# Reordering of the odd layer's closing stage: turning the residual back to rows, final RMS norm and output stores

A Trainium2 kernel in raw Bass, reviewed for correctness before it was run.

## The reference

~~~python
import math
import jax, jax.numpy as jnp
from jax import lax
import numpy as np
D_MODEL = 1024
BATCH = 1
SEQ = 512
DEPTH = 2
EXPAND = 2
D_INNER = EXPAND * D_MODEL
HEAD_DIM = 64
ROPE_THETA = 500000.0
ROPE_DIM = HEAD_DIM // 4
BLOCK = 128
EPS = 1e-6
DA_WIDTH = D_INNER // 2
DA_VDIM = 2 * HEAD_DIM
DA_HEADS = DA_WIDTH // DA_VDIM
HG_WIDTH = D_INNER - DA_WIDTH
HG_EXPAND = 128
HG_HEADS = HG_WIDTH // HG_EXPAND
HG_CHUNK = 64
SW_HEADS = D_INNER // HEAD_DIM
SW_KV_HEADS = SW_HEADS // 8
SW_WINDOW = 128
N_EVEN = (DEPTH + 1) // 2
N_ODD = DEPTH // 2
EVEN_SIZES = (DA_WIDTH, DA_WIDTH, DA_WIDTH, DA_WIDTH,
              HG_WIDTH, HG_WIDTH, HG_WIDTH, HG_WIDTH, HG_WIDTH)
ODD_SIZES = (D_INNER, SW_KV_HEADS * HEAD_DIM, SW_KV_HEADS * HEAD_DIM, D_INNER)
EVEN_IN = sum(EVEN_SIZES)
ODD_IN = sum(ODD_SIZES)
kernel_name = "hybrid_diffattn_hgrn2_swa_encoder"
def rmsnorm(x, w):
    xf = x.astype(jnp.float32)
    y = xf * lax.rsqrt(jnp.mean(xf * xf, axis=-1, keepdims=True) + EPS)
    return (y * w.astype(jnp.float32)).astype(x.dtype)
def split_cols(t, sizes):
    idx = [int(v) for v in np.cumsum(sizes)[:-1]]
    return jnp.split(t, idx, axis=-1)
def rope_tables(seq):
    inv = ROPE_THETA ** (-jnp.arange(0, ROPE_DIM, 2, dtype=jnp.float32) / ROPE_DIM)
    ang = jnp.arange(seq, dtype=jnp.float32)[:, None] * inv[None, :]
    return jnp.cos(ang), jnp.sin(ang)
def partial_rope(x, cos, sin):
    c = cos[None, :, None, :].astype(x.dtype)
    s = sin[None, :, None, :].astype(x.dtype)
    x1 = x[..., :ROPE_DIM // 2]
    x2 = x[..., ROPE_DIM // 2:ROPE_DIM]
    return jnp.concatenate([x1 * c - x2 * s, x2 * c + x1 * s, x[..., ROPE_DIM:]], axis=-1)
def differential_attention(q, k, v, lam_p, lam_init, subln_w, cos, sin):
    B, S, _ = q.shape
    H = DA_HEADS
    n = S // BLOCK
    q = partial_rope(q.reshape(B, S, 2 * H, HEAD_DIM), cos, sin).reshape(B, S, H, 2, HEAD_DIM)
    k = partial_rope(k.reshape(B, S, 2 * H, HEAD_DIM), cos, sin).reshape(B, S, H, 2, HEAD_DIM)
    v = v.reshape(B, S, H, DA_VDIM)
    lp = lam_p.astype(jnp.float32)
    lam = jnp.exp(jnp.sum(lp[0] * lp[1])) - jnp.exp(jnp.sum(lp[2] * lp[3])) + lam_init
    scale = HEAD_DIM ** -0.5
    qb = q.reshape(B, n, BLOCK, H, 2, HEAD_DIM).transpose(1, 0, 2, 3, 4, 5)
    def one_block(qx):
        s = jnp.einsum('bqhcd,bkhcd->bhcqk', qx, k, preferred_element_type=jnp.float32) * scale
        p = jax.nn.softmax(s, axis=-1)
        a = p[:, :, 0] - lam * p[:, :, 1]
        return jnp.einsum('bhqk,bkhv->bqhv', a.astype(v.dtype), v)
    o = lax.map(one_block, qb).transpose(1, 0, 2, 3, 4).reshape(B, S, H, DA_VDIM)
    o = rmsnorm(o, subln_w) * (1.0 - lam_init)
    return o.reshape(B, S, DA_WIDTH)
def hgrn2_chunk_scan(q, log_f, k, v):
    B, S, H, dk = q.shape
    dv = v.shape[-1]
    C = HG_CHUNK
    n = S // C
    def to_chunks(t):
        return t.reshape(B, n, C, H, t.shape[-1]).transpose(1, 0, 3, 2, 4)
    qc, gc, kc, vc = to_chunks(q), to_chunks(log_f), to_chunks(k), to_chunks(v)
    G = jnp.cumsum(gc, axis=3)
    tril = jnp.tril(jnp.ones((C, C), dtype=bool))[None, None, :, :, None]
    def step(state, xs):
        qb, Gb, kb, vb = xs
        diff = Gb[:, :, :, None, :] - Gb[:, :, None, :, :]
        decay = jnp.exp(jnp.where(tril, diff, -jnp.inf))
        A = jnp.einsum('bhtd,bhsd,bhtsd->bhts', qb, kb, decay)
        o = jnp.einsum('bhts,bhsv->bhtv', A, vb)
        o = o + jnp.einsum('bhtd,bhdv->bhtv', qb * jnp.exp(Gb), state)
        g_last = Gb[:, :, -1]
        k_dec = kb * jnp.exp(g_last[:, :, None, :] - Gb)
        new_state = jnp.exp(g_last)[..., None] * state + jnp.einsum('bhsd,bhsv->bhdv', k_dec, vb)
        return new_state, o
    s0 = jnp.zeros((B, H, dk, dv), jnp.float32)
    _, o = lax.scan(step, s0, (qc, G, kc, vc))
    return o.transpose(1, 0, 3, 2, 4).reshape(B, S, H, dv)
def hgrn2_bidirectional(q, f_fwd, f_bwd, i, lb, norm_w):
    B, S, _ = q.shape
    shp = (B, S, HG_HEADS, HG_EXPAND)
    qf = jax.nn.silu(q.astype(jnp.float32)).reshape(shp)
    vf = i.astype(jnp.float32).reshape(shp)
    def gates(z, lb_d):
        z = z.astype(jnp.float32).reshape(shp)
        lb_d = lb_d.reshape(HG_HEADS, HG_EXPAND)
        log_f = jnp.logaddexp(jnp.log(lb_d), jnp.log1p(-lb_d) + jax.nn.log_sigmoid(z))
        key = (1.0 - lb_d) * jax.nn.sigmoid(-z)
        return log_f, key
    lf_f, k_f = gates(f_fwd, lb[0])
    o_f = hgrn2_chunk_scan(qf, lf_f, k_f, vf)
    lf_b, k_b = gates(f_bwd, lb[1])
    rev = lambda t: jnp.flip(t, axis=1)
    o_b = rev(hgrn2_chunk_scan(rev(qf), rev(lf_b), rev(k_b), rev(vf)))
    o = rmsnorm(o_f + o_b, norm_w)
    return o.reshape(B, S, HG_WIDTH).astype(q.dtype)
def window_gqa_with_sink(q, k, v, sink, cos, sin):
    B, S, _ = q.shape
    Hkv = SW_KV_HEADS
    G = SW_HEADS // Hkv
    n = S // BLOCK
    q = partial_rope(q.reshape(B, S, SW_HEADS, HEAD_DIM), cos, sin)
    k = partial_rope(k.reshape(B, S, Hkv, HEAD_DIM), cos, sin)
    v = v.reshape(B, S, Hkv, HEAD_DIM)
    def banded(t):
        tp = jnp.pad(t, ((0, 0), (BLOCK, BLOCK), (0, 0), (0, 0))).reshape(B, n + 2, BLOCK, Hkv, HEAD_DIM)
        band = jnp.concatenate([tp[:, :-2], tp[:, 1:-1], tp[:, 2:]], axis=2)
        return band.transpose(1, 0, 2, 3, 4)
    qb = q.reshape(B, n, BLOCK, Hkv, G, HEAD_DIM).transpose(1, 0, 2, 3, 4, 5)
    kb, vb = banded(k), banded(v)
    sink_g = sink.astype(jnp.float32).reshape(Hkv, G)[None, :, :, None, None]
    q_idx = jnp.arange(BLOCK)[:, None]
    k_off = jnp.arange(3 * BLOCK)[None, :] - BLOCK
    in_window = jnp.abs(k_off - q_idx) <= SW_WINDOW
    scale = HEAD_DIM ** -0.5
    def one_block(args):
        blk, qx, kx, vx = args
        s = jnp.einsum('bqhgd,bkhd->bhgqk', qx, kx, preferred_element_type=jnp.float32) * scale
        key_pos = blk * BLOCK + k_off
        valid = in_window & (key_pos >= 0) & (key_pos < S)
        s = jnp.where(valid, s, -jnp.inf)
        m = jnp.maximum(jnp.max(s, axis=-1, keepdims=True), sink_g)
        p = jnp.exp(s - m)
        p = p / (jnp.sum(p, axis=-1, keepdims=True) + jnp.exp(sink_g - m))
        return jnp.einsum('bhgqk,bkhd->bqhgd', p.astype(vx.dtype), vx)
    o = lax.map(one_block, (jnp.arange(n), qb, kb, vb))
    return o.transpose(1, 0, 2, 3, 4, 5).reshape(B, S, SW_HEADS * HEAD_DIM)
def even_layer(x, norm_w, w_in, w_out, lam_p, lam_init, subln_w, hg_norm_w, lb, cos, sin):
    h = rmsnorm(x, norm_w)
    proj = jnp.einsum('bsd,de->bse', h, w_in)
    qa, ka, va, ga, qh, ffw, fbw, ih, gh = split_cols(proj, EVEN_SIZES)
    oa = differential_attention(qa, ka, va, lam_p, lam_init, subln_w, cos, sin) * jax.nn.silu(ga)
    ob = hgrn2_bidirectional(qh, ffw, fbw, ih, lb, hg_norm_w) * jax.nn.silu(gh)
    return jnp.einsum('bse,ed->bsd', jnp.concatenate([oa, ob], axis=-1), w_out)
def odd_layer(x, norm_w, w_in, w_out, sink, cos, sin):
    h = rmsnorm(x, norm_w)
    proj = jnp.einsum('bsd,de->bse', h, w_in)
    qc, kc, vc, gc = split_cols(proj, ODD_SIZES)
    oc = window_gqa_with_sink(qc, kc, vc, sink, cos, sin) * jax.nn.silu(gc)
    return jnp.einsum('bse,ed->bsd', oc, w_out)
def setup_inputs(seed: int = 0) -> dict:
    key = jax.random.key(seed)
    ks = jax.random.split(key, 16)
    f32 = jnp.float32
    nrm = lambda k, shp, sc: jax.random.normal(k, shp, f32) * sc
    return {
        "x": nrm(ks[0], (BATCH, SEQ, D_MODEL), 1.0),
        "norm_even": 1.0 + nrm(ks[1], (N_EVEN, D_MODEL), 0.02),
        "w_in_even": nrm(ks[2], (N_EVEN, D_MODEL, EVEN_IN), D_MODEL ** -0.5),
        "lambda_qk": nrm(ks[3], (N_EVEN, 4, HEAD_DIM), 0.1),
        "subln_w": 1.0 + nrm(ks[4], (N_EVEN, DA_VDIM), 0.02),
        "hgrn_norm_w": 1.0 + nrm(ks[5], (N_EVEN, HG_EXPAND), 0.02),
        "hgrn_lb_logits": nrm(ks[6], (2, N_EVEN, HG_WIDTH), 0.5),
        "w_out_even": nrm(ks[7], (N_EVEN, D_INNER, D_MODEL), D_INNER ** -0.5),
        "norm_odd": 1.0 + nrm(ks[8], (N_ODD, D_MODEL), 0.02),
        "w_in_odd": nrm(ks[9], (N_ODD, D_MODEL, ODD_IN), D_MODEL ** -0.5),
        "sink_logits": nrm(ks[10], (N_ODD, SW_HEADS), 0.5),
        "w_out_odd": nrm(ks[11], (N_ODD, D_INNER, D_MODEL), D_INNER ** -0.5),
        "final_norm": 1.0 + nrm(ks[12], (D_MODEL,), 0.02),
    }
def reference(x, norm_even, w_in_even, lambda_qk, subln_w, hgrn_norm_w, hgrn_lb_logits,
              w_out_even, norm_odd, w_in_odd, sink_logits, w_out_odd, final_norm):
    S = x.shape[1]
    cos, sin = rope_tables(S)
    lb_cum = jnp.cumsum(jax.nn.softmax(hgrn_lb_logits.astype(jnp.float32), axis=1), axis=1)
    lb_all = lb_cum - lb_cum[:, :1]
    for layer in range(DEPTH):
        j = layer // 2
        if layer % 2 == 0:
            lam_init = 0.8 - 0.6 * math.exp(-0.3 * layer)
            x = x + even_layer(x, norm_even[j], w_in_even[j], w_out_even[j], lambda_qk[j],
                               lam_init, subln_w[j], hgrn_norm_w[j], lb_all[:, j], cos, sin)
        else:
            x = x + odd_layer(x, norm_odd[j], w_in_odd[j], w_out_odd[j], sink_logits[j], cos, sin)
    return rmsnorm(x, final_norm)
_drawn_inputs = setup_inputs
def setup_inputs(seed=0):
    import zlib
    import numpy as np
    out = dict(_drawn_inputs(seed))
    spreads = {}
    factors = {'norm_even': 3.165,
     'lambda_qk': 8.0,
     'subln_w': 8.0,
     'hgrn_norm_w': 6.455,
     'norm_odd': 8.0,
     'sink_logits': 8.0,
     'final_norm': 2.893}
    for name, (base, spread) in spreads.items():
        noise = np.random.default_rng([zlib.crc32(name.encode()), seed]).standard_normal(out[name].shape)
        drawn = base * np.exp(spread * noise) if base else spread * noise
        out[name] = __import__('jax').numpy.asarray(drawn.astype(out[name].dtype))
    for name, factor in factors.items():
        out[name] = (out[name] * factor).astype(out[name].dtype)
    return out
~~~

## The kernel before

This version passed the check below.

Parts that the change does not touch are left out, as marked.

~~~python
from contextlib import ExitStack
import numpy as np
import concourse.bass as bass
from concourse import mybir
ALU = mybir.AluOpType
ACT = mybir.ActivationFunctionType
AX_X = mybir.AxisListType.X
F32 = mybir.dt.float32
F32R = mybir.dt.float32r
BF16 = mybir.dt.bfloat16
U8 = mybir.dt.uint8
P = 128
SEQ = 512
DM = 1024
KT = DM // P
DI = 2 * DM
HD = 64
ROPE = HD // 4
NC = SEQ // P
HEADS = 8
PAIRS = 16
LEVELS = 7
ORDER = (6, 5, 0, 1, 2, 3, 4)
LP = P + 1
WARM = 9
ODD_FIRST = (DI, DI + 2 * P, 0)
SCALE = HD ** -0.5
LAM_INIT = 0.8 - 0.6 * 1.0
EPS = 1e-6
MASKED = -1e30
EXP_LOG = "natural_log_exp_and_others"
DMA = 16
SWAP = list(range(ROPE // 2, ROPE)) + list(range(ROPE // 2)) + list(range(ROPE, 32))
# ... lines 34 to 42 left out
class Bank:
    def __init__(self, nc, ctx, name, per=0, lead=0, tensor=None):
        self.t = ctx.enter_context(nc.psum_tensor(f"bank_{name}", [P, SEQ], F32)) if tensor is None else tensor
        self.full = Count(ctx.enter_context(nc.semaphore(f"{name}_full")), per, lead)
        self.free = Count(ctx.enter_context(nc.semaphore(f"{name}_free")), per, lead)
# ... lines 48 to 53 left out
class Root:
    def __init__(self, nc, ctx, name, xT, ones, eps, squares, rstd):
        sem = lambda s: Count(ctx.enter_context(nc.semaphore(f"{name}_{s}")))
# ... lines 57 to 80 left out
class Unscaled:
    def __init__(self, nc, ctx, name, xT, w, hH, hL):
        sem = lambda s: Count(ctx.enter_context(nc.semaphore(f"{name}_{s}")))
        self.high, self.low = map(sem, ("high", "low"))
        self.xT, self.w, self.hH, self.hL = xT, w, hH, hL
    def split_high(self, act, k, of=None):
        of = self.xT[:, k] if of is None else of
        act.activation(self.hH[:, k], of, ACT.Copy, scale=self.w[:, k:k + 1]).then_inc(self.high.sem, 1)
    def split_low(self, dve, k, of=None):
        of = self.xT[:, k] if of is None else of
        dve.wait_ge(self.high.sem, self.high.at(0, k + 1))
        dve.scalar_tensor_tensor(out=self.hL[:, k], in0=of, scalar=self.w[:, k:k + 1],
                                 in1=self.hH[:, k].bitcast(F32), op0=ALU.mult,
                                 op1=ALU.subtract).then_inc(self.low.sem, 1)
class Handover:
    def __init__(self, nc, ctx, xT, wn, ones, eps, rstd):
        self.hH = ctx.enter_context(nc.sbuf_tensor("hH", [P, KT, SEQ], F32R))
        self.hL = ctx.enter_context(nc.sbuf_tensor("hL", [P, KT, SEQ], F32R))
        tensors = [ctx.enter_context(nc.psum_tensor(f"bank_proj{b}", [P, SEQ], F32)) for b in range(2)]
        self.tensors = tensors
        self.PB = [Bank(nc, ctx, "odd_proj0", 6, 2, tensors[0]), Bank(nc, ctx, "odd_proj1", 2, 3, tensors[1])]
        self.raw = Unscaled(nc, ctx, "unscaled", xT, wn[:, 1], self.hH, self.hL)
        self.rms = Root(nc, ctx, "rms_next", xT, ones, eps, None, rstd)
        self.w_landed = [Count(ctx.enter_context(nc.semaphore(f"odd_weights{i}_landed")), 1,
                               (1, 1, 2, 1)[i], DMA) for i in range(4)]
        self.rope_landed = Count(ctx.enter_context(nc.semaphore("rope_again_landed")), unit=DMA)
        self.third_high, self.third_low = (Count(ctx.enter_context(nc.semaphore(f"third_weights_{part}")))
# ... lines 108 to 114 left out
def even_layer(nc, w_raw, w_hi, w_lo, wn, rstd, xT, eye, ones, rope, eps, x, w_in, w_out, norm, lam, subln, hgw,
               rope_d, levels_d, eye_d, w_in_next, norm_next, over):
    with ExitStack() as ctx:
        sb = lambda name, shape, dt=F32: ctx.enter_context(nc.sbuf_tensor(name, shape, dt))
        sem = lambda name, *a, **k: Count(ctx.enter_context(nc.semaphore(name)), *a, **k)
# ... lines 120 to 160 left out
        PB = [Bank(nc, ctx, f"proj{b}", 3, 1, (*over.tensors, None)[b]) for b in range(3)]
        S = [Bank(nc, ctx, "score0", 10, 0), Bank(nc, ctx, "score1", 10, 0)]
        O, W = Bank(nc, ctx, "out", 6, -4), Bank(nc, ctx, "wide", 4, -3)
        T = Bank(nc, ctx, "turn", 8, 0)
        XB = [S[0], S[1], T, O, W, PB[2], S[0], S[1]]
        KEPT = (1, 2, 5, 3, 4)
# ... lines 167 to 206 left out
        SECTION = {1: 5, 2: 6, 3: 7, 4: 4, 5: 8, 6: 3, 7: 0, 8: 1, 9: 2}
# ... lines 208 to 228 left out
        LATE = {4: (PB[0], 3), 5: (PB[1], 3), 6: (PB[2], 3), 7: (W, 3)}
        LAST = {0: (S[0], 1), 1: (S[1], 1), 2: (PB[2], 4), 3: (T, 1), 4: (W, 0), 5: (O, 0), 6: (S[0], 2), 7: (S[1], 2)}
# ... lines 231 to 909 left out
        def _(dve):
# ... lines 911 to 940 left out
            def last_lambda():
# ... lines 942 to 944 left out
                dve.wait_ge(lam_steps.sem, lam_steps.at(0, 4))
                dve.tensor_scalar(lam_t, lam_t, LAM_INIT, None, ALU.add).then_inc(lam_steps.sem, 1)
                dve.wait_ge(lam_steps.sem, lam_steps.at(0, 5))
                dve.wait_ge(ready.sem, ready.at(0, 6))
# ... lines 949 to 1018 left out
            def rotate(h, n):
# ... lines 1020 to 1034 left out
                if n == 7:
                    dve.tensor_scalar(parts[:, 0], turned[:, 0], SCALE, None, ALU.mult).then_inc(roped.sem, 1)
                    dve.wait_ge(roped.sem, roped.at(h, i + 4))
                    dve.scalar_tensor_tensor(out=parts[:, 1], in0=turned[:, 0], scalar=SCALE,
# ... lines 1039 to 1338 left out
def odd_layer(nc, w_raw, w_hi, w_lo, rstd, xT, eye, rope, eps, w_in, w_out, norm_out, sink_d, band_d, out, over):
    with ExitStack() as ctx:
        sb = lambda name, shape, dt=F32: ctx.enter_context(nc.sbuf_tensor(name, shape, dt))
        sem = lambda name, *a, **k: Count(ctx.enter_context(nc.semaphore(name)), *a, **k)
        SLOTS = 4
# ... lines 1344 to 1363 left out
        sink, neg_sink = sb("sink", [P, 2 * PAIRS]), sb("neg_sink", [P, 2 * PAIRS])
        row_squares, row_rstd = sb("row_squares", [P, NC, 2]), sb("row_rstd", [P, NC])
        band = sb("band", [P, 3 * P])
        lowest = sb("lowest", [P, 2, 2])
        w_final = soft[:, :, :].rearrange("p a t -> p (a t)")
        rows = [w[:, :, :].rearrange("p k c -> p (k c)") for w in w_raw]
        swapped = vt[:].rearrange("p (t q) -> p t q", q=P)
        neg_max = small[:, 16:32]
        row_sum, weight = small[:, 32:48], small[:, 48:64]
        PB = over.PB
        S = [Bank(nc, ctx, f"odd_score{a}", 8) for a in range(2)]
        T = [Bank(nc, ctx, f"odd_turn{a}", 8, a) for a in range(2)]
        O, W = Bank(nc, ctx, "odd_out", 4), Bank(nc, ctx, "odd_wide", 6, -5)
# ... lines 1377 to 1398 left out
        pair_high, pair_low = sem("pair_y_high"), sem("pair_y_low")
        row_turned, row_squared, row_rooted = ([sem(f"pair{p}_rows_{what}") for p in range(2)]
                                               for what in ("turned", "squared", "rooted"))
        row_weighted = sem("rows_weighted")
        kept_vector, kept_scalar = sem("rows_kept_vector"), sem("rows_kept_scalar")
        final_landed, stores = sem("final_norm_landed", unit=DMA), sem("stored", unit=DMA)
        ROWS = {(0, 0): (S[0], 10), (1, 0): (S[1], 10), (0, 1): (W, 10), (1, 1): (O, 5),
                (2, 0): (T[0], 10), (3, 0): (PB[0], 7), (2, 1): (T[1], 10), (3, 1): (PB[1], 4)}
        ADDED = {(0, 0): ((O, 4), (S[0], 9)), (0, 1): ((S[1], 9), (W, 9)),
                 (1, 0): ((PB[0], 6), (T[0], 9)), (1, 1): ((T[1], 9), (PB[1], 3))}
        TWO = {(0, 0): (O, 4), (0, 2): (S[0], 9), (0, 4): (S[1], 9), (0, 6): (W, 9),
# ... lines 1410 to 1437 left out
        def _(sp):
# ... lines 1439 to 1464 left out
                    for i in range(2):
                        sp.dma_start(qs[HD * i:HD * i + HD, half, c, :].bitcast(F32),
                                     parts[HD * c:HD * c + HD, i, :].bitcast(F32)).then_inc(q_moved.sem, DMA)
            def move_k(g, roped_to):
                sp.wait_ge(roped.sem, roped.at(0, roped_to))
                for c in range(2):
                    to = ks[:, (2 * g + c) * 2 * SEQ:(2 * g + c + 1) * 2 * SEQ].rearrange("p (i t) -> p i t", i=2)
                    for i in range(2):
                        sp.dma_start(to[HD * i:HD * i + HD].bitcast(F32),
                                     parts[HD * c:HD * c + HD, :, :].bitcast(F32)).then_inc(k_moved.sem, DMA)
            load(0, 1)
            sp.dma_start(sink[:], sink_d.broadcast_to([P, 2 * PAIRS])).then_inc(landed.sem, DMA)
            sp.dma_start(band[:], band_d).then_inc(landed.sem, DMA)
            move_k(0, -10)
            move_q(0, 0, -5)
            load(0, 2)
            load(0, 3)
            move_k(1, 0)
            def iteration(h, zeroth, last):
                for n in (4,) if zeroth else (3, 4):
                    if last:
                        load_last(n - 3)
                    else:
                        load(h, n)
                if S[1].full.due(h, 0):
                    sp.wait_ge(S[1].full.sem, S[1].full.at(h, 0))
                sp.sem_inc(load_go.sem, 1)
                move_q(h, 1, 5)
                if not last:
                    load(h, 5)
                    load(h, 6)
                    load_out(h, 0)
                    load_out(h, 1)
                    sp.wait_ge(S[1].full.sem, S[1].full.at(h, tile_use(0, 3)))
                    sp.sem_inc(load_go.sem, 1)
                    move_q(h, 0, 10)
            iteration(0, True, False)
            with sp.Fori(1, HEADS - 1) as h:
                iteration(h, False, False)
            iteration(HEADS - 1, False, True)
            sp.dma_start(w_final, norm_out.broadcast_to([P, DM])).then_inc(final_landed.sem, DMA)
            for t, scalar_n, vector_n in ((0, 0, 2), (1, 1, 3)):
                if scalar_n:
                    sp.wait_ge(kept_scalar.sem, kept_scalar.at(0, scalar_n))
                sp.wait_ge(kept_vector.sem, kept_vector.at(0, vector_n))
                sp.dma_start(out[t * P:(t + 1) * P, :], rows[t]).then_inc(stores.sem, DMA)
            for t, i, kept, n in ((2, 0, kept_scalar, 2), (2, 1, kept_vector, 4), (3, 1, kept_vector, 5)):
                sp.wait_ge(kept.sem, kept.at(0, n))
                sp.dma_start(out[t * P:(t + 1) * P, i * SEQ:(i + 1) * SEQ],
                             rows[t][:, i * SEQ:(i + 1) * SEQ]).then_inc(stores.sem, DMA)
            sp.wait_ge(stores.sem, stores.at(0, 6))
        @block.tensor
        def _(pe):
            def proj(h, n, first=0, end=KT):
                bank, use = bank_of(h, n)
                if first == 0:
                    if n == -3:
                        pe.wait_ge(over.third_low.sem, over.third_low.at(0, 1))
                    else:
                        pe.wait_ge(w_low.sem, w_low.at(h, n))
                    if bank.free.due(h, use - 1):
                        pe.wait_ge(bank.free.sem, bank.free.at(h, use - 1))
                s = slot(n)
                for k in range(first, end):
                    mm = split_product(pe, bank[:], w_hi[s][:, k], w_lo[s][:, k], hH[:, k], hL[:, k],
                                       k == 0, k == KT - 1)
                if end == KT:
                    mm.then_inc(bank.full.sem, through(h, n))
            def scores(h, half, t):
                lo, n = window(t)
                if t == 0:
                    pe.wait_ge(q_moved.sem, q_moved.at(h, 4 * half))
                for a in range(2):
                    if S[a].free.due(h, tile_use(half, t) - 1):
                        pe.wait_ge(S[a].free.sem, S[a].free.at(h, tile_use(half, t) - 1))
                    at, query = S[a][:, 0:n * P], qs[:, half, a, t * P:(t + 1) * P]
                    for part in range(2):
                        keys = ks[:, bass.ds((2 * key_head(h, half) + part) * SEQ + lo * P, n * P)]
                        mm = pe.matmul(at, query, keys, start=part == 0, stop=part == 1)
                    mm.then_inc(S[a].full.sem, 1)
            def turns(h, half, t):
                _, n = window(t)
                for a in range(2):
                    use = tile_use(half, t)
                    pe.wait_ge(softened[a].sem, softened[a].at(h, tile_use(half, t)))
                    if T[a].free.due(h, use - 1):
                        pe.wait_ge(T[a].free.sem, T[a].free.at(h, use - 1))
                    for j in range(n):
                        mm = pe.transpose(T[a][:, j * P:(j + 1) * P], probs[:, t % 2, a, j * P:(j + 1) * P], eye[:])
                    mm.then_inc(T[a].full.sem, 1)
            def values(h, half, t, group):
                lo, n = window(t)
# ... lines 1557 to 1678 left out
            def open_two(p, j, halves=(0, 1)):
# ... lines 1680 to 1682 left out
                for i in halves:
                    split_product(pe, bank[:, pair(i)], w_hi[slot(3)][:, j + i], w_lo[slot(3)][:, j + i],
                                  parts[:, 0, pair(p)], parts[:, 1, pair(p)], i == 0, False)
            def close_two(p, j):
                bank, use = TWO[p, j]
                pe.wait_ge(pair_low.sem, pair_low.at(0, p + 1))
# ... lines 1689 to 1709 left out
            def turn_pair_weight(p):
# ... lines 1711 to 1715 left out
                mm.then_inc(W.full.sem, 1)
            def turn_back(t, i):
                bank, use = ROWS[t, i]
                pe.wait_ge(bank.free.sem, bank.free.at(HEADS - 1, use - 1))
                for k in range(4):
                    added_bank, added_use = ADDED[t // 2, i][k // 2]
                    pe.wait_ge(added_bank.free.sem, added_bank.free.at(HEADS - 1, added_use))
                    mm = pe.transpose(bank[:, k * P:(k + 1) * P], xT[:, 4 * i + k, t * P:(t + 1) * P], eye[:])
                mm.then_inc(row_turned[t // 2].sem, 1)
            first_head()
            with pe.Fori(1, HEADS // 2) as h:
                iteration(h, 0, 0)
            iteration(HEADS // 2, 1, 0)
            with pe.Fori(HEADS // 2 + 1, HEADS - 1) as h:
                iteration(h, 1, 1)
            iteration(HEADS - 1, 1, 1, last=True)
            turns(HEADS - 1, 0, 3)
            scores(HEADS - 1, 1, 0)
            late_tile(4, W, 4)
            late_tile(5, PB[0], 4)
            values(HEADS - 1, 0, 3, 1)
            turns(HEADS - 1, 1, 0)
            scores(HEADS - 1, 1, 1)
            turn_weight(HEADS - 1, 0, 5)
            late_tile(6, PB[0], 5)
            values(HEADS - 1, 1, 0, 1)
            turns(HEADS - 1, 1, 1)
            scores(HEADS - 1, 1, 2)
            late_tile(7, W, 6)
            values(HEADS - 1, 1, 1, 1)
            add_first_part(6, PB[0])
            add_first_part(7, W)
            turns(HEADS - 1, 1, 2)
            scores(HEADS - 1, 1, 3)
            open_two(1, 0)
            turn_pair_weight(0)
            open_two(0, 2, (0,))
            last_values(2)
            turns(HEADS - 1, 1, 3)
            open_two(0, 2, (1,))
            open_two(0, 4)
            last_values(3)
            open_two(0, 0)
            turn_pair_weight(1)
            close_two(0, 0)
            close_two(0, 2)
            close_two(0, 4)
            close_two(0, 6)
            open_two(1, 2)
            open_two(1, 4)
            turn_back(0, 0)
            turn_back(1, 0)
            close_two(1, 0)
            close_two(1, 2)
            turn_back(0, 1)
            turn_back(1, 1)
            close_two(1, 4)
            turn_back(2, 0)
            turn_back(3, 0)
            close_two(1, 6)
            turn_back(2, 1)
            turn_back(3, 1)
        @block.scalar
        def _(act):
            def high(h, n):
                s = slot(n)
                act.wait_ge(w_in_sem[s].sem, w_in_sem[s].at(h, (n + 2) // SLOTS))
                if n != 1:
                    bank, use = bank_of(h, n - (SLOTS if n > 1 else 3))
                    act.wait_ge(bank.full.sem, bank.full.at(h, use))
                act.activation(w_hi[s][:], w_raw[s][:], ACT.Copy).then_inc(w_high.sem, 1)
            def high_out(h, m):
                act.wait_ge(o_in[m].sem, o_in[m].at(h, 1))
                act.wait_ge(W.full.sem, W.full.at(h, 6))
                act.activation(o_hi[:, m], o_raw[:, m], ACT.Copy).then_inc(o_high.sem, 1)
            def soft_max(h, half, t):
                _, n = window(t)
                for a in range(2):
                    i = 8 * half + 2 * t + a
                    at = probs[:, t % 2, a, 0:n * P]
                    act.wait_ge(S[a].free.sem, S[a].free.at(h, tile_use(half, t)))
                    act.activation(at, at, ACT.Exp, bias=neg_max[:, i:i + 1], scale=-1.0,
                                   accum_out=row_sum[:, i:i + 1]).then_inc(softened[a].sem, 1)
            def high_turn(h, half, t):
                _, n = window(t)
                for a in range(2):
                    act.wait_ge(T[a].full.sem, T[a].full.at(h, tile_use(half, t)))
                    act.activation(probsT[:, 0, 0:n, a], chunked(T[a][:, 0:n * P]),
                                   ACT.Copy).then_inc(probs_high[a].sem, 1)
            def spread_weight(h, half):
                act.wait_ge(weighed.sem, weighed.at(h, 2 * half + 2))
                act.activation(spread[:], weight[:, 8 * half:8 * half + 8].unsqueeze(2).broadcast_to([P, 2 * NC, HD]),
                               ACT.Copy).then_inc(spread_out.sem, 1)
            def swap_halves(h, half, i):
                act.wait_ge(O.full.sem, O.full.at(h, 2 * half + i + 1))
                by_head = O[:].rearrange("p (t a q) -> p t a q", t=2, a=2)
                act.activation(swapped[0:HD, 0:2], by_head[HD:P, :, 0], ACT.Copy).then_inc(swap.sem, 1)
                act.activation(swapped[HD:P, 0:2], by_head[0:HD, :, 1], ACT.Copy).then_inc(swap.sem, 1)
            def high_y(h, half):
                act.wait_ge(scaled_y.sem, scaled_y.at(h, half + 1))
                act.wait_ge(W.full.sem, W.full.at(h, 6))
# ... lines 1817 to 1905 left out
            def high_pair(p):
                act.wait_ge(W.free.sem, W.free.at(HEADS - 1, 7 + p))
                act.wait_ge(W.full.sem, W.full.at(HEADS - 1, 6))
                act.activation(y[:, 1, 0, pair(p)], gated[:, 1, pair(p)], ACT.Copy).then_inc(pair_high.sem, 1)
            def square_rows(p, ats):
                for n, (t, i) in ats:
                    act.wait_ge(row_turned[p].sem, row_turned[p].at(0, n))
                    act.activation(ks[:, (2 * t + i) * SEQ:(2 * t + i + 1) * SEQ], ROWS[t, i][0][:], ACT.Square,
                                   accum_out=row_squares[:, t, i:i + 1]).then_inc(row_squared[p].sem, 1)
            def root_rows(p):
                at = row_rstd[:, 2 * p:2 * p + 2]
                act.wait_ge(row_rooted[p].sem, row_rooted[p].at(0, 1))
                act.activation(at, at, ACT.Ln, bias=eps, scale=1.0 / DM).then_inc(row_rooted[p].sem, 1)
                act.wait_ge(row_rooted[p].sem, row_rooted[p].at(0, 2))
                act.activation(at, at, ACT.Exp, scale=-0.5).then_inc(row_rooted[p].sem, 1)
            def scale_weighted(t, i, n):
                at = rows[t][:, i * SEQ:(i + 1) * SEQ]
                act.wait_ge(row_rooted[t // 2].sem, row_rooted[t // 2].at(0, 3))
                act.wait_ge(row_weighted.sem, row_weighted.at(0, n))
                act.activation(at, at, ACT.Copy, scale=row_rstd[:, t:t + 1]).then_inc(kept_scalar.sem, 1)
            iteration(0, True, False)
            with act.Fori(1, HEADS - 1) as h:
                iteration(h, False, False)
            iteration(HEADS - 1, False, True)
            silu(HEADS - 1, 2, 1)
            act.preload_act_table_set(EXP_LOG)
            high_turn(HEADS - 1, 0, 3)
            soft_max(HEADS - 1, 1, 0)
            spread_weight(HEADS - 1, 0)
            swap_halves(HEADS - 1, 0, 1)
            high_turn(HEADS - 1, 1, 0)
            soft_max(HEADS - 1, 1, 1)
            exp_pair_sink(0)
            high_first_y()
            high_turn(HEADS - 1, 1, 1)
            soft_max(HEADS - 1, 1, 2)
            swap_halves(HEADS - 1, 1, 0)
            high_turn(HEADS - 1, 1, 2)
            spread_pair(0)
            soft_max(HEADS - 1, 1, 3)
            high_turn(HEADS - 1, 1, 3)
            exp_pair_sink(1)
            high_pair(0)
            spread_pair(1)
            swap_last()
            high_pair(1)
            square_rows(0, ((1, (0, 0)), (2, (1, 0)), (3, (0, 1)), (4, (1, 1))))
            root_rows(0)
            square_rows(1, ((1, (2, 0)), (2, (3, 0))))
            scale_weighted(1, 1, 4)
            square_rows(1, ((3, (2, 1)), (4, (3, 1))))
            root_rows(1)
            scale_weighted(2, 0, 5)
            scale_weighted(3, 0, 6)
            act.wait_ge(kept_scalar.sem, kept_scalar.at(0, 3))
            act.dma_start(out[3 * P:4 * P, 0:SEQ], rows[3][:, 0:SEQ]).then_inc(stores.sem, DMA)
        @block.vector
        def _(dve):
            def scale_rope():
                dve.wait_ge(over.rope_landed.sem, over.rope_landed.at(0, 1))
                for i in range(2):
                    dve.tensor_tensor(rope[:, i], rope[:, i], rstd[:], ALU.mult).then_inc(rope_scaled.sem, 1)
                dve.wait_ge(rope_scaled.sem, rope_scaled.at(0, 2))
            def take_values(g):
                dve.wait_ge(PB[1].full.sem, PB[1].full.at(0, g - 2))
                if v_turned.due(0, g):
                    dve.wait_ge(v_turned.sem, v_turned.at(0, g))
                dve.tensor_tensor(vt[:], PB[1][:], rstd[:], ALU.mult).then_inc(PB[1].free.sem, 1)
            def scale_gate(h, n, half, weight_use=None):
                bank, use = bank_of(h, n)
                dve.wait_ge(bank.full.sem, bank.full.at(h, use))
                if weight_use is not None:
                    dve.wait_ge(W.free.sem, W.free.at(h, weight_use))
                dve.tensor_tensor(gate[:, half], bank[:], rstd[:], ALU.mult).then_inc(bank.free.sem, through(h, n))
            ROTATED = {-5: -15, -3: -10, -1: -5, 0: 0, 1: 0, 3: 5}
            def rotate(h, n):
                bank, use = bank_of(h, n)
                i = ROTATED[n]
                dve.wait_ge(bank.full.sem, bank.full.at(h, use))
                if roped.due(h, i):
                    dve.wait_ge(roped.sem, roped.at(h, i))
                dve.tensor_tensor(turned[:, 0], bank[:], rope[:, 0], ALU.mult).then_inc(roped.sem, 1)
                dve.stream_shuffle(turned[:, 1], bank[:], SWAP).then_inc(bank.free.sem, through(h, n))
                dve.wait_ge(bank.free.sem, bank.free.at(h, use))
                dve.tensor_tensor(turned[:, 1], turned[:, 1], rope[:, 1], ALU.mult).then_inc(roped.sem, 1)
                dve.wait_ge(roped.sem, roped.at(h, i + 2))
                dve.tensor_tensor(turned[:, 0], turned[:, 0], turned[:, 1], ALU.add).then_inc(roped.sem, 1)
            def part(h, n):
                i = ROTATED[n]
                dve.wait_ge(roped.sem, roped.at(h, i + 3))
                if n in (-3, 0):
                    dve.wait_ge(k_moved.sem, k_moved.at(0, 4 if n else 8))
                elif n == -1:
                    dve.wait_ge(q_moved.sem, q_moved.at(0, 0))
                elif n > 0:
                    dve.wait_ge(q_moved.sem, q_moved.at(h, 4 * (n // 2)))
# ... lines 2002 to 2089 left out
            dve.wait_ge(landed.sem, landed.at(0, 2))
            dve.tensor_scalar(neg_sink[:], sink[:], -1.0, None, ALU.mult).then_inc(ready.sem, 1)
            dve.wait_ge(ready.sem, ready.at(0, 1))
            rotate(0, -3)
# ... lines 2094 to 2209 left out
                sinks = sink[:, 2 * KT + 2 * (HEADS - 1):2 * KT + 2 * HEADS].unsqueeze(1).broadcast_to([P, 2, 2])
                by_tile = lambda ap: ap[:, 8 + 4 * p:12 + 4 * p].rearrange("p (t a) -> p t a", a=2)
                dve.tensor_tensor(by_tile(weight), by_tile(neg_max), sinks, ALU.add).then_inc(pair_shift.sem, 1)
            def weigh_pair(p):
                at = slice(8 + 4 * p, 12 + 4 * p)
                dve.wait_ge(pair_exp.sem, pair_exp.at(0, p + 1))
                for a in range(2):
                    dve.wait_ge(softened[a].sem, softened[a].at(HEADS - 1, tile_use(1, 2 * p + 1)))
                dve.tensor_tensor(weight[:, at], weight[:, at], row_sum[:, at], ALU.add).then_inc(pair_weighed.sem, 1)
                dve.wait_ge(pair_weighed.sem, pair_weighed.at(0, 2 * p + 1))
                dve.reciprocal(weight[:, at], weight[:, at]).then_inc(pair_weighed.sem, 1)
            def gate_pair(p):
                dve.wait_ge(PB[1].free.sem, PB[1].free.at(HEADS - 1, 1))
                dve.wait_ge(added.sem, added.at(HEADS - 1, 2 + p + 1))
                if p:
                    dve.wait_ge(PB[1].free.sem, PB[1].free.at(HEADS - 1, 2))
                else:
                    dve.wait_ge(O.free.sem, O.free.at(HEADS - 1, 3))
                dve.tensor_tensor(gated[:, 1, pair(p)], gate[:, 1, pair(p)], summed[:, pair(p)],
                                  ALU.mult).then_inc(pair_gated.sem, 1)
            def weight_pair(p):
                dve.wait_ge(W.full.sem, W.full.at(HEADS - 1, 7 + p))
                dve.wait_ge(pair_gated.sem, pair_gated.at(0, p + 1))
                dve.tensor_tensor(gated[:, 1, pair(p)], gated[:, 1, pair(p)], W[:, pair(p)],
                                  ALU.mult).then_inc(W.free.sem, 1)
            def low_pair(p):
                dve.wait_ge(pair_high.sem, pair_high.at(0, p + 1))
                dve.tensor_tensor(y[:, 1, 1, pair(p)], gated[:, 1, pair(p)], y[:, 1, 0, pair(p)].bitcast(F32),
                                  ALU.subtract).then_inc(pair_low.sem, 1)
            def add_two(p, j):
                bank, use = TWO[p, j]
                dve.wait_ge(bank.full.sem, bank.full.at(HEADS - 1, use))
                dve.tensor_tensor(xT[:, j:j + 2, pair(p)], xT[:, j:j + 2, pair(p)], chunked(bank[:], 2 * P),
                                  ALU.add).then_inc(bank.free.sem, 1)
            def sum_rows(p):
                at = slice(2 * p, 2 * p + 2)
                dve.wait_ge(row_squared[p].sem, row_squared[p].at(0, 4))
                dve.tensor_tensor(row_rstd[:, at], row_squares[:, at, 0], row_squares[:, at, 1],
                                  ALU.add).then_inc(row_rooted[p].sem, 1)
            def weight_rows(t, i, n):
                cols = slice(i * SEQ, (i + 1) * SEQ)
                dve.wait_ge(row_squared[t // 2].sem, row_squared[t // 2].at(0, n))
                dve.tensor_tensor(rows[t][:, cols], ROWS[t, i][0][:], w_final[:, cols],
                                  ALU.mult).then_inc(row_weighted.sem, 1)
            def scale_weighted(t, i, n):
                at = rows[t][:, i * SEQ:(i + 1) * SEQ]
                dve.wait_ge(row_rooted[0].sem, row_rooted[0].at(0, 3))
                dve.wait_ge(row_weighted.sem, row_weighted.at(0, n))
                dve.tensor_scalar(at, at, row_rstd[:, t:t + 1], None, ALU.mult).then_inc(kept_vector.sem, 1)
            def keep_rows(t, i):
                cols = slice(i * SEQ, (i + 1) * SEQ)
                dve.wait_ge(row_rooted[t // 2].sem, row_rooted[t // 2].at(0, 3))
                dve.scalar_tensor_tensor(out=rows[t][:, cols], in0=ROWS[t, i][0][:], scalar=row_rstd[:, t:t + 1],
                                         in1=w_final[:, cols], op0=ALU.mult, op1=ALU.mult).then_inc(kept_vector.sem, 1)
            iteration(0, True, False)
            with dve.Fori(1, HEADS - 1) as h:
                iteration(h, False, False)
            iteration(HEADS - 1, False, True)
            maxima(HEADS - 1, 1, 0)
            weigh(HEADS - 1, 0)
            low_turn(HEADS - 1, 0, 3)
            add_late(4, W, 4)
            add_late(5, PB[0], 4)
            add_halves(HEADS - 1, 0, 1)
            low_turn(HEADS - 1, 1, 0)
            maxima(HEADS - 1, 1, 1)
            shift_pair_sink(0)
            apply_weight(HEADS - 1, 0, 5)
            scale_y(HEADS - 1, 0, HEADS - 1, 5)
            low_first_y()
            low_turn(HEADS - 1, 1, 1)
            maxima(HEADS - 1, 1, 2)
            weigh_pair(0)
            add_late(6, PB[0], 5)
            add_late(7, W, 6)
            maxima(HEADS - 1, 1, 3)
            shift_pair_sink(1)
            low_turn(HEADS - 1, 1, 2)
            add_halves(HEADS - 1, 1, 0)
            gate_pair(0)
            low_turn(HEADS - 1, 1, 3)
            weight_pair(0)
            weigh_pair(1)
            low_pair(0)
            add_last_halves()
            gate_pair(1)
            weight_pair(1)
            add_two(0, 0)
            low_pair(1)
            add_two(0, 2)
            add_two(0, 4)
            add_two(0, 6)
            add_two(1, 0)
            dve.wait_ge(final_landed.sem, final_landed.at(0, 1))
            weight_rows(0, 0, 1)
            add_two(1, 2)
            weight_rows(1, 0, 2)
            weight_rows(0, 1, 3)
            sum_rows(0)
            add_two(1, 4)
            weight_rows(1, 1, 4)
            add_two(1, 6)
            weight_rows(2, 0, 1)
            weight_rows(3, 0, 2)
            scale_weighted(0, 0, 1)
            scale_weighted(0, 1, 3)
            sum_rows(1)
            scale_weighted(1, 0, 2)
            keep_rows(2, 1)
            keep_rows(3, 1)
def hybrid_encoder(nc, x, norm_even, w_in_even, lambda_qk, subln_w, hgrn_norm_w, w_out_even, norm_odd, w_in_odd,
                   sink_logits, w_out_odd, final_norm, rope_d, levels_d, eye_d, band_d, out):
    with ExitStack() as ctx:
        sb = lambda name, shape, dt=F32: ctx.enter_context(nc.sbuf_tensor(name, shape, dt))
        xT = sb("xT", [P, KT, SEQ])
        eye, ones, eps = sb("eye", [P, P]), sb("ones", [P, P]), sb("eps", [P, 1])
        rope = sb("rope", [P, 2, SEQ])
        rstd, wn = sb("rstd", [P, SEQ]), sb("wn", [P, 2, KT])
        w_raw = [sb(f"w_raw{i}", [P, KT, P]) for i in range(3)]
        w_hi, w_lo = ([sb(f"w_{part}{i}", [P, KT, P], F32R) for i in range(3)] for part in ("hi", "lo"))
        over = Handover(nc, ctx, xT, wn, ones[:], eps[:], rstd[:])
        even_layer(nc, w_raw, w_hi, w_lo, wn, rstd, xT, eye, ones[:], rope, eps[:], x, w_in_even,
                   w_out_even, norm_even, lambda_qk, subln_w,
                   hgrn_norm_w, rope_d, levels_d, eye_d, w_in_odd, norm_odd, over)
        odd_layer(nc, w_raw, w_hi, w_lo, rstd, xT, eye, rope, eps[:], w_in_odd, w_out_odd, final_norm, sink_logits,
                  band_d, out, over)
def constants():
    f32 = np.float32
    inv = f32(500000.0) ** (-np.arange(0, ROPE, 2, dtype=f32) / f32(ROPE))
    ang = np.arange(SEQ, dtype=f32)[None, :] * inv[:, None].astype(f32)
    cos, sin = np.cos(ang).astype(f32), np.sin(ang).astype(f32)
    rope = np.zeros((P, 2, SEQ), f32)
    rope[:, 0] = 1.0
    n = ROPE // 2
    for base in (0, HD):
        rope[base:base + n, 0] = rope[base + n:base + 2 * n, 0] = cos
        rope[base:base + n, 1] = -sin
        rope[base + n:base + 2 * n, 1] = sin
    i = np.arange(P)
    levels = np.stack([(i[:, None] >> l + 1 == i[None, :] >> l + 1) & (i[:, None] >> l != i[None, :] >> l)
                       for l in range(LEVELS)], 1).astype(f32)
    q, k = i[:, None], i[None, :]
    band = np.concatenate([np.where(k >= q, 0.0, MASKED), 0.0 * (q + k), np.where(k <= q, 0.0, MASKED)], 1).astype(f32)
    return {"rope": rope, "levels": levels, "eye": np.eye(P, dtype=f32), "band": band}
def kernel(x, norm_even, w_in_even, lambda_qk, subln_w, hgrn_norm_w, hgrn_lb_logits, w_out_even, norm_odd, w_in_odd,
           sink_logits, w_out_odd, final_norm):
    import concourse.bacc as bacc
    from concourse.bass_utils import run_bass_kernel_spmd as run
    x, w_in_even, w_out_even = np.asarray(x), np.asarray(w_in_even), np.asarray(w_out_even)
# ... lines 2359 to 2371 left out
    for name, a in arrays.items():
        feeds[f"in_{name}"] = a = np.ascontiguousarray(a)
        args.append(nc.dram_tensor(f"in_{name}", a.shape, mybir.dt.from_np(a.dtype), kind="ExternalInput").ap())
    args.append(nc.dram_tensor("out", (SEQ, DM), F32, kind="ExternalOutput").ap())
# ... lines 2376 to 2378 left out
~~~

## The change

The change reorganises the end of the odd layer, where the residual is transposed back to row layout, squared, normalised, weighted and stored. The first two row tiles are turned back as one group ahead of the second pair's output products. The Vector engine begins multiplying by the final norm weight as soon as a block is turned. The Scalar engine now scales all the left halves, and the Vector engine finishes the right halves in one fused instruction. Stores go out in half-row pieces as each one is ready.

~~~diff
--- before.py
+++ after.py
@@ -1502,18 +1502,15 @@
             with sp.Fori(1, HEADS - 1) as h:
                 iteration(h, False, False)
             iteration(HEADS - 1, False, True)
             sp.dma_start(w_final, norm_out.broadcast_to([P, DM])).then_inc(final_landed.sem, DMA)
-            for t, scalar_n, vector_n in ((0, 0, 2), (1, 1, 3)):
-                if scalar_n:
-                    sp.wait_ge(kept_scalar.sem, kept_scalar.at(0, scalar_n))
-                sp.wait_ge(kept_vector.sem, kept_vector.at(0, vector_n))
-                sp.dma_start(out[t * P:(t + 1) * P, :], rows[t]).then_inc(stores.sem, DMA)
-            for t, i, kept, n in ((2, 0, kept_scalar, 2), (2, 1, kept_vector, 4), (3, 1, kept_vector, 5)):
+            for t, i, kept, n in ((0, 0, kept_scalar, 1), (1, 0, kept_scalar, 2), (0, 1, kept_vector, 1),
+                                  (1, 1, kept_vector, 2), (2, 0, kept_scalar, 3), (2, 1, kept_vector, 3),
+                                  (3, 1, kept_vector, 4)):
                 sp.wait_ge(kept.sem, kept.at(0, n))
                 sp.dma_start(out[t * P:(t + 1) * P, i * SEQ:(i + 1) * SEQ],
                              rows[t][:, i * SEQ:(i + 1) * SEQ]).then_inc(stores.sem, DMA)
-            sp.wait_ge(stores.sem, stores.at(0, 6))
+            sp.wait_ge(stores.sem, stores.at(0, 8))
         @block.tensor
         def _(pe):
             def proj(h, n, first=0, end=KT):
                 bank, use = bank_of(h, n)
@@ -1762,18 +1759,15 @@
             close_two(0, 4)
             close_two(0, 6)
             open_two(1, 2)
             open_two(1, 4)
-            turn_back(0, 0)
-            turn_back(1, 0)
-            close_two(1, 0)
-            close_two(1, 2)
-            turn_back(0, 1)
-            turn_back(1, 1)
-            close_two(1, 4)
+            for i in range(2):
+                turn_back(0, i)
+                turn_back(1, i)
+            for j in range(0, KT, 2):
+                close_two(1, j)
             turn_back(2, 0)
             turn_back(3, 0)
-            close_two(1, 6)
             turn_back(2, 1)
             turn_back(3, 1)
         @block.scalar
         def _(act):
@@ -1950,15 +1944,15 @@
             swap_last()
             high_pair(1)
             square_rows(0, ((1, (0, 0)), (2, (1, 0)), (3, (0, 1)), (4, (1, 1))))
             root_rows(0)
-            square_rows(1, ((1, (2, 0)), (2, (3, 0))))
-            scale_weighted(1, 1, 4)
-            square_rows(1, ((3, (2, 1)), (4, (3, 1))))
+            scale_weighted(0, 0, 1)
+            scale_weighted(1, 0, 2)
+            square_rows(1, ((1, (2, 0)), (2, (3, 0)), (3, (2, 1)), (4, (3, 1))))
             root_rows(1)
-            scale_weighted(2, 0, 5)
-            scale_weighted(3, 0, 6)
-            act.wait_ge(kept_scalar.sem, kept_scalar.at(0, 3))
+            scale_weighted(2, 0, 3)
+            scale_weighted(3, 0, 4)
+            act.wait_ge(kept_scalar.sem, kept_scalar.at(0, 4))
             act.dma_start(out[3 * P:4 * P, 0:SEQ], rows[3][:, 0:SEQ]).then_inc(stores.sem, DMA)
         @block.vector
         def _(dve):
             def scale_rope():
@@ -2247,16 +2241,11 @@
                 dve.tensor_tensor(row_rstd[:, at], row_squares[:, at, 0], row_squares[:, at, 1],
                                   ALU.add).then_inc(row_rooted[p].sem, 1)
             def weight_rows(t, i, n):
                 cols = slice(i * SEQ, (i + 1) * SEQ)
-                dve.wait_ge(row_squared[t // 2].sem, row_squared[t // 2].at(0, n))
+                dve.wait_ge(row_turned[t // 2].sem, row_turned[t // 2].at(0, n))
                 dve.tensor_tensor(rows[t][:, cols], ROWS[t, i][0][:], w_final[:, cols],
                                   ALU.mult).then_inc(row_weighted.sem, 1)
-            def scale_weighted(t, i, n):
-                at = rows[t][:, i * SEQ:(i + 1) * SEQ]
-                dve.wait_ge(row_rooted[0].sem, row_rooted[0].at(0, 3))
-                dve.wait_ge(row_weighted.sem, row_weighted.at(0, n))
-                dve.tensor_scalar(at, at, row_rstd[:, t:t + 1], None, ALU.mult).then_inc(kept_vector.sem, 1)
             def keep_rows(t, i):
                 cols = slice(i * SEQ, (i + 1) * SEQ)
                 dve.wait_ge(row_rooted[t // 2].sem, row_rooted[t // 2].at(0, 3))
                 dve.scalar_tensor_tensor(out=rows[t][:, cols], in0=ROWS[t, i][0][:], scalar=row_rstd[:, t:t + 1],
@@ -2298,24 +2287,21 @@
             low_pair(1)
             add_two(0, 2)
             add_two(0, 4)
             add_two(0, 6)
-            add_two(1, 0)
             dve.wait_ge(final_landed.sem, final_landed.at(0, 1))
             weight_rows(0, 0, 1)
+            weight_rows(1, 0, 2)
+            add_two(1, 0)
+            sum_rows(0)
             add_two(1, 2)
-            weight_rows(1, 0, 2)
-            weight_rows(0, 1, 3)
-            sum_rows(0)
             add_two(1, 4)
-            weight_rows(1, 1, 4)
             add_two(1, 6)
+            keep_rows(0, 1)
+            keep_rows(1, 1)
             weight_rows(2, 0, 1)
+            sum_rows(1)
             weight_rows(3, 0, 2)
-            scale_weighted(0, 0, 1)
-            scale_weighted(0, 1, 3)
-            sum_rows(1)
-            scale_weighted(1, 0, 2)
             keep_rows(2, 1)
             keep_rows(3, 1)
 def hybrid_encoder(nc, x, norm_even, w_in_even, lambda_qk, subln_w, hgrn_norm_w, w_out_even, norm_odd, w_in_odd,
                    sink_logits, w_out_odd, final_norm, rope_d, levels_d, eye_d, band_d, out):
~~~

## The check

The check is the build for the chip, then a run in the instruction-level simulator with its race detector on. The run must end, and the outputs must be finite and agree with the reference within bounds. The ways it can end:

A. it passes
B. a data race: two accesses to the same memory (SBUF, PSUM or DRAM) that nothing orders, a PSUM bank conflict among them
C. a semaphore race: a wait that different increments can meet, or an increment or clear that is not ordered with a wait and can change what the wait sees
D. deadlock or hang: instructions wait on each other for ever, whether the build finds the cycle, the simulator stops, or the run times out
E. NaN or inf turns up in an output or on the way
F. wrong values: finite, but they differ from the reference by more than the check allows
G. a read of memory that was never written or still holds another tile's data, or an access out of bounds
H. the build refuses the kernel: no space, an operand or instruction that the hardware rules do not allow, or a check of the builder such as low-precision accumulation
I. the chip stops the program with an error

## The review, before the run

**PSUM banks of the turned rows (highest risk).** `turn_back` fills one bank per `ROWS[t, i]` and increments `row_turned`. Two engines then read that whole bank:
- The Scalar engine reads it in `square_rows`: `act.activation(ks[...], ROWS[t, i][0][:], ACT.Square, ...)`.
- The Vector engine reads it in `weight_rows`: `dve.tensor_tensor(rows[t][:, cols], ROWS[t, i][0][:], w_final[:, cols], ...)`.

Before the change, `weight_rows` waited on `row_squared`. The product does not need the squares, so for this data that wait only kept the two readers apart. Now it waits on `row_turned[t // 2].at(0, n)`, the same count that releases the matching `square_rows` entry.

Block by block:
- (0,0) in S[0]: ACT, after `high_pair(1)`, waits `row_turned[0] >= 1`. DVE, after `add_two(0, 6)` and `final_landed`, waits for the same value. PE issues `turn_back(0, 0)` after `close_two(0, 6)`, so both engines are probably waiting when it completes. Nothing orders their full-bank reads.
- (1,0) in S[1]: both wait for 2, with no edge between them.
- (2,0) in T[0]: both wait for `row_turned[1] >= 1`, and DVE reaches `sum_rows(1)` only afterwards. Unordered.
- (3,0) in PB[0]: `sum_rows(1)` precedes it on DVE and waits for `row_squared[1] >= 4`, so it is ordered.
- (0,1), (1,1), (2,1), (3,1): `keep_rows` waits for `row_rooted >= 3`, which follows all four squares. Ordered.

The Trainium skill's page "PSUM — Partial Sum Buffer" counts a ScalarE read against a VectorE read of one bank and quadrant as a collision. Both accesses here cover all 128 partitions. The visible older code never leaves ACT and DVE reads of one bank unordered.

**Bank reuse by PE.** `turn_back(0,0)` and `turn_back(1,0)` wait for S[0] and S[1] free at 9. `turn_back(0,1)` waits for W free at 9, and `turn_back(1,1)` for O free at 4. The second group waits for T[0] 9, PB[0] 6, T[1] 9 and PB[1] 3, all released by `add_two(1, j)`. Safe.

**xT.** `add_two(1, j)` writes columns 256 to 511. The early turns read columns 0 to 255. The later turns wait on the `ADDED` entries. Safe.

**Deadlock.** DVE's `add_two(1, 0)` needs `close_two(1, 0)`, which follows only turns that depend on earlier additions. `sum_rows(0)` needs four squares, all fed by turns PE issues before that close. `root_rows(0)` needs `sum_rows(0)`. `sum_rows(1)` needs four squares whose turns depend on additions already issued. No cycle.

**Semaphore counts.**
- `row_weighted` reaches 4 in the order (0,0), (1,0), (2,0), (3,0), matching ACT's 1, 2, 3, 4.
- `kept_scalar` reaches 4; SP uses 1, 2, 3 and ACT's own store uses 4.
- `kept_vector` reaches 4 in the order (0,1), (1,1), (2,1), (3,1), matching SP's 1, 2, 3, 4.
- `row_rooted[p]` counts one from DVE and two chained ones from ACT.
- Seven SP stores and one ACT store make 8, as `stores.at(0, 8)` asks.

**SBUF reuse.** `rows` aliases `w_raw`. The old `row_squared` wait also ordered DVE behind ACT's earlier reads. ACT's raw-to-high copies should still be ordered through DVE's low split, which needs the high part; that code is not shown. In-place scaling follows `row_weighted`. Each store covers only its finished half-row, and the halves are disjoint bytes.

**Numerics and shapes.** Every half-row still gets value × weight × rstd, with two multiplications at most in another order. Slices are 512 columns, all eight blocks are stored once, and no operand form is new.

**Least trusted place:** the `row_turned` wait in `weight_rows`. The remaining doubt is whether the race detector counts two reads of one bank as a conflict.

A 0.16, B 0.76, C 0.02, D 0.02, E 0.005, F 0.015, G 0.005, H 0.005, I 0.01

Forecast: B

## The result

The version failed with a data race.

~~~text
PsumBankConflict: PSUM bank conflict (core 0): Activation READ(bank_odd_score0) and the earlier DVE READ(bank_odd_score0) both use PSUM bank 2, partitions 0-31, and nothing orders them: the earlier instruction is DVE instruction #1906 and engine Activation is only synchronized with DVE instructions through #1903. Two engines may not access one 2048-byte PSUM bank within the same 32-partition quadrant at the same time, reads included and whether or not their bytes overlap (here partitions 0-127 on DVE and 0-127 on Activation): the bank is one single-ported RAM per partition and the hardware does not arbitrate. On trn2 the NEFF runs to completion and NRT reports TRAINIUM_NC_ERROR_TYPE_PSUM_COLLISION (NRT_EXEC_COMPLETED_WITH_ERR, code 1004), a colliding read can return corrupted data and a colliding Activation or DVE write is mostly dropped; measured for every pairing of a PE write, an Activation read or write and a DVE read or write in one block, clean across quadrants and across banks. Order the two with a semaphore wait, or put them on different banks. (neuron-cc's scheduler fences such pairs, in a pass concourse does not run; Tile serializes the accesses to each PSUM bank.)
Prior Instruction I-8010 : DVE TensorTensor wait:S[pair0_rows_turned]>=1 out=[dt.float32@w_raw0_set:[[1024, 128], [1, 512]]] in=[dt.float32@bank_odd_score0_set:[[512, 128], [1, 512]], dt.float32@soft2_set:[[1024, 128], [1, 512]]] op=AluOpType.mult  update:S[rows_weighted]++1
Current Instruction I-7154 : ACT Activation wait:S[pair0_rows_turned]>=1 out=[dt.float32r@ks2_set:[[4096, 128], [1, 512]], dt.float32@row_squares_set:[[8, 128], [1, 1]]] in=[dt.float32@bank_odd_score0_set:[[512, 128], [1, 512]], 0, 1, 0] func=ActivationFunctionType.Square  update:S[pair0_rows_squared]++1
~~~

## The repair

A later version passed the same check. Against the failing version:

~~~diff
--- before.py
+++ after.py
@@ -2236,19 +2236,19 @@
                 dve.tensor_tensor(xT[:, j:j + 2, pair(p)], xT[:, j:j + 2, pair(p)], chunked(bank[:], 2 * P),
                                   ALU.add).then_inc(bank.free.sem, 1)
             def sum_rows(p):
                 at = slice(2 * p, 2 * p + 2)
                 dve.wait_ge(row_squared[p].sem, row_squared[p].at(0, 4))
                 dve.tensor_tensor(row_rstd[:, at], row_squares[:, at, 0], row_squares[:, at, 1],
                                   ALU.add).then_inc(row_rooted[p].sem, 1)
             def weight_rows(t, i, n):
                 cols = slice(i * SEQ, (i + 1) * SEQ)
-                dve.wait_ge(row_turned[t // 2].sem, row_turned[t // 2].at(0, n))
+                dve.wait_ge(row_squared[t // 2].sem, row_squared[t // 2].at(0, n))
                 dve.tensor_tensor(rows[t][:, cols], ROWS[t, i][0][:], w_final[:, cols],
                                   ALU.mult).then_inc(row_weighted.sem, 1)
             def keep_rows(t, i):
                 cols = slice(i * SEQ, (i + 1) * SEQ)
                 dve.wait_ge(row_rooted[t // 2].sem, row_rooted[t // 2].at(0, 3))
                 dve.scalar_tensor_tensor(out=rows[t][:, cols], in0=ROWS[t, i][0][:], scalar=row_rstd[:, t:t + 1],
                                          in1=w_final[:, cols], op0=ALU.mult, op1=ALU.mult).then_inc(kept_vector.sem, 1)
             iteration(0, True, False)
             with dve.Fori(1, HEADS - 1) as h:
~~~

## Why

**The fault.** After `turn_back(0, 0)`, the turned block lies in the bank named by `ROWS[0, 0]`, which is `(S[0], 10)`. `S[0]` is the bank called `odd_score0`. Two engines read it, and both read all of it:

- The Scalar engine runs `act.activation(ks[...], ROWS[t, i][0][:], ACT.Square, ...)` in `square_rows`, after `act.wait_ge(row_turned[p].sem, row_turned[p].at(0, n))`.
- The Vector engine runs `dve.tensor_tensor(rows[t][:, cols], ROWS[t, i][0][:], w_final[:, cols], ...)` in `weight_rows`.

The change replaced the wait in `weight_rows` on `row_squared` with `dve.wait_ge(row_turned[t // 2].sem, row_turned[t // 2].at(0, n))`. Both reads of block (0, 0) are now released by the same value, `row_turned[0] >= 1`. PE supplies that value with `mm.then_inc(row_turned[t // 2].sem, 1)`. PE precedes both readers, but neither reader precedes the other.

**The message.** The prior instruction is a DVE multiply that waits on `pair0_rows_turned>=1`, writes `w_raw0` and updates `rows_weighted`; this is `weight_rows(0, 0, 1)`. The current one is an ACT `Square` with the same wait, updating `pair0_rows_squared`; this is the (0, 0) entry of `square_rows(0, ...)`.

The DVE distance fits the code. `turn_back(0, 0)` waits for the `ADDED` entries `(O, 4)` and `(S[0], 9)`, and the table `TWO` shows these to be the banks of `add_two(0, 0)` and `add_two(0, 2)`. After those come `add_two(0, 4)`, `add_two(0, 6)` and `weight_rows(0, 0, 1)`. That makes three instructions, matching #1903 to #1906 if separate waits take no number; the numbering rule is not shown.

**Other blocks.** The check names only block (0, 0). By the code, (1, 0) in `S[1]` and (2, 0) in `T[0]` had the same unordered pair in the failing version (not run separately). Block (3, 0) was ordered, since `sum_rows(1)` waits for four squares before `weight_rows(3, 0, 2)`.

**The repair.** One line changes: `weight_rows` again waits on `row_squared[t // 2].at(0, n)`. `square_rows` increments that semaphore on the Square itself, so the Vector read starts only after the Scalar read of the same bank has completed. The counts agree: the squares of each group run in the order (t, 0), (t + 1, 0), then the right halves. Values 1 and 2 therefore belong to the same left blocks that `weight_rows` takes with `n` equal to 1 and 2. One line covers all four `weight_rows` calls.

This is a cure, because the two accesses become ordered in time. No data passes from the squares to the products. The products need the turn, which this wait still covers because each Square waits on `row_turned`; waiting for the square rather than the turn is what keeps the two bank reads apart. The new order closes no cycle: the squares that the DVE now waits for depend on turns, on earlier Scalar instructions and on DVE instructions issued earlier, and the repaired version passed.

**Lines that have nothing to do with it.** The repair leaves the rest of the change in place:

- the regrouped `turn_back` and `close_two` calls;
- the half-row stores and `stores.at(0, 8)`;
- `scale_weighted` on the Scalar engine for all left halves;
- `keep_rows` on the right halves, whose bank reads follow all squares of their group through `row_rooted`.

**Not settled.** How much of the intended overlap the repair gives up is not shown. No comparison with the reference is shown for the failing run, so its numerical result is unknown.

## On a chip

Yes, it would do harm whenever the two reads overlap in time. The tool message and the Trainium skill's page "PSUM — Partial Sum Buffer" both say that a ScalarE read against a VectorE read of one bank and quadrant raises `PSUM_COLLISION`, that the run completes with status 1004, and that colliding reads can return wrong data. Both engines wait on the same semaphore value, so overlap is likely, but this kernel was not run on a chip.

## The review in hindsight

The review named the fault and the right letter. The deciding step was to look past the data dependence and ask what the old wait had protected: "for this data that wait only kept the two readers apart". It then set the new waits side by side, saw that `weight_rows` and `square_rows` are both released by `row_turned[0] >= 1`, and wrote "Nothing orders their full-bank reads." The tool reported exactly that pair in `S[0]`.

Going block by block also separated the unordered cases from those held apart by `sum_rows(1)` or `row_rooted`. That agrees with a repair that changed only `weight_rows`.

It left open "whether the race detector counts two reads of one bank as a conflict" and kept 0.16 on a pass for it. The page it relied on counts reads against reads explicitly for the chip, and the check's description lists a PSUM bank conflict among the races, so that doubt could have been smaller.

## What to carry to other kernels

When a change moves a wait to an earlier event because the data is ready then, ask what else the old wait ordered. In PSUM, two engines that only read one bank still need an edge between them if they touch the same 32-partition quadrant. For each bank, list every engine that reads or writes it; for every two of them, look for a wait that puts one access after the other, first of all where both are released by the same semaphore value.
